# A change to a kernel

A Trainium2 kernel in raw Bass. Each change is traced through the code before it is run; then its result is given, and at the end why.

## The inputs

From the reference program:

~~~python
D_MODEL = 1024
BATCH = 1
SEQ = 256
DEPTH = 2
EPS = 1e-6
D_FF = -(-8 * D_MODEL // (3 * 256)) * 256
POOL_WINDOWS = (2, 4, 8, 16)
POOL_WIDTH = D_MODEL // 2
POOL_GROUP = POOL_WIDTH // len(POOL_WINDOWS)
HGRN_HEADS = 4
HGRN_DK = 128
HGRN_DV = (D_MODEL // 2) // HGRN_HEADS
HGRN_CHUNK = 64
HGRN_KW = HGRN_HEADS * HGRN_DK
HGRN_VW = HGRN_HEADS * HGRN_DV
HYB_IN = POOL_WIDTH + 2 * HGRN_KW + 2 * HGRN_VW
HYB_OUT = POOL_WIDTH + HGRN_VW
DIL_GROUPS = ((128, 1), (512, 4), (2048, 16))
ATT_HEADS_PER_GROUP = 8
ATT_HEAD_DIM = 64
ATT_GROUP_WIDTH = ATT_HEADS_PER_GROUP * ATT_HEAD_DIM
N_ATT_HEADS = len(DIL_GROUPS) * ATT_HEADS_PER_GROUP
ATT_QKV = 3 * len(DIL_GROUPS) * ATT_GROUP_WIDTH
ATT_OUT = ATT_GROUP_WIDTH
REL_BUCKETS = 32
REL_MAX_DIST = 2048
N_HYB = (DEPTH + 1) // 2
N_ATT = DEPTH // 2
HEAD_DIM = 128
BLOCK = 128
GRID_W = 64
NEG_INF = -1e30
RET_HEADS = D_MODEL // 256
RET_DK = 128
RET_DV = 256
RET_CHUNK = 128
RET_THETA = 10000.0
SWA_KV_HEADS = 2
def setup_inputs(seed=0):
    out = dict(first_inputs(seed))
    for name, value in second_inputs(seed + 1).items():
        if name != "x":
            out[name + "_2"] = value
    return out
def setup_inputs(seed=0):
    import zlib
    import numpy as np
    out = dict(_drawn_inputs(seed))
    spreads = {}
    factors = {'ret_norm_2': 4.264,
     'swa_q_norm_2': 8.0,
     'swa_k_norm_2': 8.0,
     'swa_sink_2': 8.0,
     'ax_q_norm_2': 8.0,
     'ax_k_norm_2': 8.0}
    for name, (base, spread) in spreads.items():
        noise = np.random.default_rng([zlib.crc32(name.encode()), seed]).standard_normal(out[name].shape)
        drawn = base * np.exp(spread * noise) if base else spread * noise
        out[name] = __import__('jax').numpy.asarray(drawn.astype(out[name].dtype))
    for name, factor in factors.items():
        out[name] = (out[name] * factor).astype(out[name].dtype)
    return out
~~~

## The kernel

This version passes the check below. Parts that the changes do not touch are left out, as marked.

~~~python
from contextlib import ExitStack
import concourse.bass as bass
from concourse import mybir
F32 = mybir.dt.float32
F32R = mybir.dt.float32r
ALU = mybir.AluOpType
ACT = mybir.ActivationFunctionType
AX = mybir.AxisListType.X
P = 128
S = 256
D = 1024
KD = D // P
# ... lines 13 to 23 left out
DG, DH, DE = 3, 8, 64
DIL_SCALE = DE ** -0.5
HEAD_SCALE = P ** -0.5
VLEN_DIL, VLEN_SWA = 384, 512
PHASES = [("hyb_in", 10), ("hyb_out", 4), ("ffn0", 3 * NG1), ("qkv", 18), ("att_out", 2), ("ffn1", 3 * NG1),
          ("even_in", 18), ("even_out", 8), ("mlp0", 2 * NG2), ("odd_in", 6), ("odd_out", 4), ("mlp1", 2 * NG2)]
FIRST, _n = {}, 0
ADA_FIRST = 8
for _name, _k in PHASES:
    FIRST[_name] = _n
# ... lines 34 to 36 left out
BLOCK0 = {"hyb_in": 0, "qkv": 5, "even_in": 14, "odd_in": 23}
# ... lines 38 to 45 left out
cols_in const_in wrow_in0 wrow_in1 grow_in sil_c ada_in0 ada_in1 ada_step ada_used ada_pe cols_sum gates_sum gates_ready x_in
raw_in0 raw_in1 raw_in2 raw_in3 raw_in4 raw_in5 hi_ready lo_ready pe_used y_bank
ssq_y mean_y root_y y_gated x_ready ssq_x mean_x root_x xn_ready mod_ready turned h32_ready hhi_ready hlo_ready
proj_free
# ... lines 50 to 52 left out
sig_ready hg_prep hg_scores hg_masked hg_merged hg_step hg_copied hg_o hg_sq hg_ssq hg_r hg_ln hg_fin hyb_hi hyb_lo
vec_dil vec_dil_c vec_out vec_swa
# ... lines 55 to 58 left out
out_done dve_step act_step one_ready
""".split()
def program(nc, t):
    with ExitStack() as ctx:
# ... lines 63 to 68 left out
        ps = ctx.enter_context(nc.psum_tensor("ps", [P, 8, 512], F32))
# ... lines 70 to 73 left out
        x = sb(ctx, "x", [P, 2, D])
# ... lines 75 to 78 left out
        ones = sb(ctx, "ones", [P, P])
# ... lines 80 to 83 left out
        small = sb(ctx, "small", [P, 6, 16])
        with ExitStack() as first:
            ada_ring = sb(first, "ada_ring", [P, 2, 4, 512])
            acc_a = sb(first, "acc_a", [P, 6 * 512])
            gg = sb(first, "gg", [P, 2, D])
            grow = sb(first, "grow", [P, D])
            with ExitStack() as r:
                xn1 = sb(r, "xn1", [P, 2, D])
                h321 = sb(r, "h321", [P, 2, 512])
                vtab = sb(r, "vtab", [33, 24 + 8])
                voh = sb(r, "voh", [33, 3 * VLEN_DIL + VLEN_SWA])
                vrow = sb(r, "vrow", [8, 3 * VLEN_DIL + VLEN_SWA])
# ... lines 96 to 105 left out
                bandqk = sb(r, "bandqk", [P, 2048])
# ... lines 107 to 114 left out
            with ExitStack() as r:
                f2 = sb(r, "f2", [P, 24, S])
                tok2 = sb(r, "tok2", [P, 2, 1536])
                dbias = sb(r, "dbias", [P, 3, DG, S])
                prob2 = sb(r, "prob2", [P, 2, 9 * P])
                pt2 = sb(r, "pt2", [P, 9 * P])
        with ExitStack() as r:
            xn2 = sb(r, "xn2", [P, 2, D])
# ... lines 123 to 190 left out
        def xn_of(j):
            return (xn1, h321) if j < 4 else (xn2, h322)
        def slot(n):
            return (n + ADA_FIRST) % RAW
        def in_count(n):
            return 16 * ((n + ADA_FIRST) // RAW + 1)
        def hgrn_level(lv):
            m = 2 ** lv // 2
            bufs = [(bandqk[:, 0:1024], bandqk[:, 1024:2048]),
                    (pooled[:, :, :].rearrange("p a b -> p (a b)"), sq1[:, :, :].rearrange("p a b -> p (a b)"))]
            cur, nxt = [[a.rearrange("p (b two m) -> p b two m", two=2, m=m) for a in bufs[(lv + i + 1) % 2]]
                        for i in range(2)]
            return cur, nxt, 1024 // (2 * m)
# ... lines 204 to 210 stand in the diff
            return pooled[:, :, :].rearrange("p a b -> p (a b)"), sq1[:, :, :].rearrange("p a b -> p (a b)")
        def src_cols(w, col0, kh):
            return w[kh * 512:(kh + 1) * 512, bass.ds(col0, 512)].rearrange("(k p) n -> p k n", p=P), 4
        def src_up(w, col0):
            return w[:, bass.ds(col0, GW)].rearrange("(k p) n -> p k n", p=P), 8
# ... lines 216 to 219 left out
        HYB = [("A", 0, 0), ("B", 1024, 4), ("B", 512, 0), ("A", 1536, 512), ("B", 2048, 8)]
# ... lines 221 to 228 left out
        def _(sp):
            def load(n, it, src):
                ap, k = src
                if n >= RAW:
                    sp.wait_ge(s["lo_ready"], 2 * (n - RAW) + 2 + 12 * it)
                elif n + ADA_FIRST >= RAW:
                    sp.wait_ge(s["ada_used"], n + ADA_FIRST - RAW + 1)
                    sp.wait_ge(s["ada_pe"], n + ADA_FIRST - RAW + 1)
                dst = raw[:, slot(n), :].rearrange("p (k n) -> p k n", k=k)
                sp.dma_start(dst, ap).then_inc(raw_in[slot(n)], 16)
            def proj(n, w, blocks, it=0, step=0):
                for b, (_, col0, _) in enumerate(blocks):
                    for kh in range(2):
                        load(n + 2 * b + kh, it, src_cols(w, col0 + step * it, kh))
            def swiglu(n, layer):
# ... lines 244 to 246 left out
                with sp.Fori(0, (NG1 - 1) // 2) as i:
# ... lines 248 to 252 left out
            def mlp(n, layer, iters):
                wi, wo = up2[layer], down2[layer]
                load(n, 0, src_up(wi, 0))
                with sp.Fori(0, iters) as i:
                    for j in range(3):
                        load(n + 1 + 2 * j, i, src_up(wi, (3 * i + j + 1) * GW))
                        load(n + 2 + 2 * j, i, src_down(wo, (3 * i + j) * GW))
                for g in range(3 * iters, NG2):
                    if g + 1 < NG2:
                        load(n + 1 + 2 * g, 0, src_up(wi, (g + 1) * GW))
# ... lines 263 to 268 stand in the diff
            swiglu(FIRST["ffn0"], 0)
            proj(FIRST["qkv"], t["att_w_qkv"][0], QKV_A)
            with sp.Fori(0, 2) as i:
                proj(FIRST["qkv"] + 6, t["att_w_qkv"][0], QKV_B, i, 1536)
            for c in range(2):
                load(FIRST["att_out"] + c, 0, src_down(t["att_w_out"][0], c * 2 * P))
            swiglu(FIRST["ffn1"], 1)
            proj(FIRST["even_in"], t["w_in_even_2"][0], EVEN)
# ... lines 277 to 279 left out
            proj(FIRST["odd_in"], t["w_in_odd_2"][0], ODD)
# ... lines 281 to 283 left out
            for i in range(4):
                tt, c = i // 2, slice((i % 2) * 512, (i % 2 + 1) * 512)
                sp.wait_ge(s["x_ready"], 4 * 7 + i + 1)
                sp.dma_start(t["out"][0, tt * P:(tt + 1) * P, c], x[:, tt, c]).then_inc(s["out_done"], 16)
            sp.wait_ge(s["out_done"], 64)
        @block.gpsimd
        def _(pool):
            def ada_blocks(first, blocks):
                for i, (j, n) in enumerate(blocks):
                    b = first + i
                    for kh in range(2):
                        if b:
                            pool.wait_ge(s["ada_step"], 8 * (b - 1) + 4 * (kh + 1))
                        src, _ = src_cols(t["ada_w"][j // 2, j % 2], n, kh)
                        pool.dma_start(ada_ring[:, kh, :, :], src).then_inc(ada_in[kh], 16)
            def bias_row(j):
                pool.dma_start(gg[:, j % 2, :], row_of(t["ada_b"][j // 2, j % 2, 2 * D:], D)) \
                    .then_inc(s[f"wrow_in{j % 2}"], 16)
            def gain_row(j):
                if j:
                    pool.wait_ge(s["gates_ready"], j)
                pool.dma_start(grow[:, :], row_of(t["norm_post"][j // 2, j % 2], D)).then_inc(s["grow_in"], 16)
            SHIFT_SCALE, GATE = [0, 512, 1024, 1536], [2048, 2560]
            pool.wait_ge(s["ada_used"], ADA_FIRST)
# ... lines 308 to 325 left out
            for h in range(DH):
                if h >= 3:
                    pool.wait_ge(s["dl_bias"], 2 * (h - 2))
                src = bass.AP(t["vec_dil"].tensor, t["vec_dil"].offset + h * VLEN_DIL,
                              [[1, P], [DH * VLEN_DIL, DG], [1, S]])
# ... lines 331 to 348 left out
        def _(act):
            A = nc.scalar
            def split(H, it=0):
                if isinstance(it, int) and H >= HALVES:
                    return
                n, h = H // 2, H % 2
                if h == 0:
                    act.wait_ge(raw_in[slot(n)], in_count(n) + 16 * it)
                if H >= 4:
                    act.wait_ge(s["pe_used"], H - 3 + 12 * it)
                A.copy(whi[:, H % 4, :], raw[:, slot(n), h * HALF:(h + 1) * HALF]).then_inc(s["hi_ready"], 1)
            def evac(b, done, kind, dst, f, tok, it=0, per=0):
                act.wait_ge(s["pe_used"], done + 12 * it)
                pair = 2 * (b % 3)
                if kind == "B":
                    out = f[:, bass.ds(dst + per * it, 4), :].rearrange("p a b -> p (a b)")
                    A.copy(out, flat(pair)).then_inc(s["proj_free"], 1)
                elif kind == "A":
                    A.copy(tok[:, :, dst:dst + 512], ps[:, pair:pair + 2, :]).then_inc(s["proj_free"], 1)
                else:
                    A.copy(f[:, dst[0]:dst[0] + 2, :].rearrange("p a b -> p (a b)"), ps[:, pair, :])
                    A.copy(tok[:, :, dst[1]:dst[1] + 256], ps[:, pair + 1, :].rearrange("p (a b) -> p a b", a=2)) \
                        .then_inc(s["proj_free"], 1)
            def proj(name, blocks, f, tok, at=0, it=0, per=0):
                for b, (kind, _, dst) in enumerate(blocks):
                    for q in range(4):
                        split(2 * (FIRST[name] + 2 * (at + b)) + 4 + q, it)
                    evac(BLOCK0[name] + at + b, 2 * FIRST[name] + 4 * (at + b + 1), kind, dst, f, tok, it, per)
            def rest_of(name, nloads):
                for q in range(2 * nloads - 2):
                    split(2 * FIRST[name] + 4 + q)
            def rsqrt(dst, src, scale, sem_ln, n_ln, sem_r):
                A.activation(dst, src, ACT.Ln, bias=eps[:, 0:1], scale=scale).then_inc(sem_ln, 1)
                act.wait_ge(sem_ln, n_ln)
                A.activation(dst, dst, ACT.Exp, scale=-0.5).then_inc(sem_r, 1)
# ... lines 384 to 386 left out
            eps = small[:, 5, 0:1]
# ... lines 388 to 393 left out
            def square_x(j, i):
                c = slice((i % 2) * 512, (i % 2 + 1) * 512)
                act.wait_ge(s["x_ready"], 4 * (j - 1) + i + 1) if j else act.wait_ge(s["x_in"], 16)
                A.activation(xn_of(j)[0][:, i // 2, c], x[:, i // 2, c], ACT.Square,
                             accum_out=stat[:, 4 + i:5 + i]).then_inc(s["ssq_x"], 1)
            def root(dst, half, total, sem_mean, n, sem_root):
                act.wait_ge(s[sem_mean], n)
                small_n[0] += 1
                A.activation(dst, half, ACT.Ln, bias=total, scale=1.0 / D).then_inc(s["act_step"], 1)
                act.wait_ge(s["act_step"], small_n[0])
                A.activation(dst, dst, ACT.Exp, scale=-0.5).then_inc(s[sem_root], 1)
            def root_y(p, tt):
                act.wait_ge(s["ssq_y"], 4 * p + 2 * tt + 2)
                root(small[:, 5, 1 + tt:2 + tt], stat[:, 2 * tt + 1:2 * tt + 2], small[:, 5, 5 + tt:6 + tt],
                     "mean_y", 2 * p + tt + 1, "root_y")
            def root_x(j, tt):
                act.wait_ge(s["ssq_x"], 4 * j + 2 * tt + 2)
                root(small[:, 5, 3 + tt:4 + tt], stat[:, 5 + 2 * tt:6 + 2 * tt], small[:, 5, 7 + tt:8 + tt],
                     "mean_x", 2 * j + tt + 1, "root_x")
            def norms(j):
# ... lines 414 to 424 left out
                root_x(j, 0)
                square_x(j, 2)
                square_x(j, 3)
                root_x(j, 1)
            def pre(j):
                if j < 4:
                    act.wait_ge(s["mod_ready"], j + 1)
                for k in range(KD):
# ... lines 433 to 435 left out
                    elif j < 4:
# ... lines 437 to 439 left out
                        A.activation(h32_slot(j, k), turned_ps(j, k), ACT.Identity, bias=shcol[:, j, k:k + 1],
                                     scale=scol[:, j, k:k + 1])
                        A.activation(hhi[:, k, :], turned_ps(j, k), ACT.Identity, bias=shcol[:, j, k:k + 1],
                                     scale=scol[:, j, k:k + 1]).then_inc(s["hhi_ready"], 1)
                    else:
                        act.wait_ge(s["turned"], 8 * j + bank_last(j, k) + 1)
                        A.activation(hhi[:, k, :], turned_ps(j, k), ACT.Copy,
                                     scale=scol[:, j, k:k + 1]).then_inc(s["hhi_ready"], 1)
                    for H in splits_after(j, k):
                        split(H)
            def swiglu(n, call):
                H0, G = 2 * n, NG1 * call
                def body(g, it=0, before=range(2), after=range(2, 6)):
# ... lines 453 to 455 left out
                    for q in before:
                        split(H0 + 8 + 6 * g + q, it)
# ... lines 458 to 463 left out
                    for q in after:
                        split(H0 + 8 + 6 * g + q, it)
                tables(SILU)
                for q in range(4):
                    split(H0 + 4 + q)
# ... lines 469 to 476 left out
            def mlp(n, call, iters):
                H0, G = 2 * n, NG2 * call
                def body(g, it=0, splits=range(4)):
# ... lines 480 to 487 left out
                    for q in splits:
                        split(H0 + 6 + 4 * g + q, it)
                for q in range(2):
                    split(H0 + 4 + q)
# ... lines 492 to 494 left out
                    for g in range(3):
                        body(g, i)
                for g in range(3 * iters, NG2):
                    body(g, 0, SPLITS.get(g, range(4)))
            act.dma_start(cols[:, :], t["cols"]).then_inc(s["cols_in"], 16)
# ... lines 500 to 506 stand in the diff
            act.wait_ge(s["one_ready"], 1)
            for g in range(3):
                act.wait_ge(s["vec_dil"], g + 1)
                A.copy(vrow[:, g * VLEN_DIL:(g + 1) * VLEN_DIL], ps[0:8, 4 + g, 0:VLEN_DIL]).then_inc(s["vec_dil_c"], 1)
            act.wait_ge(s["vec_dil"], 4)
            A.copy(vrow[:, 3 * VLEN_DIL:], ps[0:8, 7, :]).then_inc(s["vec_dil_c"], 1)
            act.wait_ge(s["vec_dil_c"], 4)
            act.dma_start(t["vec_dil"].rearrange("g h n -> h g n"),
# ... lines 515 to 520 stand in the diff
            A.activation(stat[:, 12:16], stat[:, 8:12], ACT.Exp).then_inc(s["lb_act"], 1)
            act.wait_ge(s["vec_out"], 32)
            act.dma_start(masks[:, :, :], t["masks"]).then_inc(s["band_in"], 16)
            act.dma_start(bandqk[:, :], t["band"]).then_inc(s["band_in"], 16)
            act.dma_start(poolw[:, :, :], t["pool_w"][0].rearrange("g c d -> c g d")).then_inc(s["band_in"], 16)
            fl = f1[:, :, :].rearrange("p a b -> p (a b)")
            for b in range(3):
                proj("hyb_in", HYB[b:b + 1], f1, tok1, b)
                if b == 1:
                    act.wait_ge(s["proj_free"], 2)
                    A.activation(sq1[:, :, :].rearrange("p a b -> p (a b)"), fl[:, 1024:2048], ACT.Sigmoid,
                                 scale=-1.0).then_inc(s["sig_ready"], 1)
                    act.wait_ge(s["sig_ready"], 1)
                    A.activation(fl[:, 1024:2048], fl[:, 1024:2048], ACT.Sigmoid).then_inc(s["sig_ready"], 1)
# ... lines 535 to 537 left out
            act.wait_ge(s["proj_free"], 3)
            A.activation(fl[:, 0:1024], fl[:, 0:1024], ACT.Silu).then_inc(s["sig_ready"], 1)
            act.wait_ge(s["pool_y"], 1)
            for g in range(4):
                A.activation(y1[:, g, :], ps[:, 6 + g // 2, (g % 2) * S:(g % 2 + 1) * S], ACT.Copy,
                             scale=col("pool_scale", g)).then_inc(s["pool_yc"], 1)
            def level_copies(lv):
                (q4, k4), (qn, kn), _ = hgrn_level(lv)
                act.wait_ge(s["hg_prep"], 2)
# ... lines 547 to 561 left out
            for i in range(8):
# ... lines 563 to 566 left out
                if i == 4:
                    evac(3, 2 * FIRST["hyb_in"] + 16, "A", 512, f1, tok1)
                if i < 7:
                    split(2 * FIRST["hyb_in"] + 16 + i)
            evac(4, 2 * FIRST["hyb_in"] + 20, "B", 8, f1, tok1)
# ... lines 572 to 577 left out
            act.wait_ge(s["proj_free"], 5)
            A.activation(fl[:, 2048:3072], fl[:, 2048:3072], ACT.Silu).then_inc(s["sig_ready"], 1)
            tables(LN_EXP)
            split(2 * FIRST["hyb_in"] + 23)
# ... lines 582 to 599 left out
            proj("qkv", QKV_A, f2, tok2)
            with act.Fori(0, 2) as i:
                proj("qkv", QKV_B, f2, tok2, 3, i, 12)
            def dl_exp(h):
                for tt, a, n in ((1, 0, 768), (0, 768, 384)):
                    k = 2 * h + 1 - tt
                    act.wait_ge(s["dl_z"], k + 1)
                    A.activation(prob2[:, h % 2, a:a + n], prob2[:, h % 2, a:a + n], ACT.Exp,
                                 bias=small[:, 0, k:k + 1], accum_out=small[:, 1, k:k + 1]).then_inc(s["dl_e"], 1)
# ... lines 609 to 628 left out
            for b in range(9):
                proj("even_in", EVEN[b:b + 1], f3, tok3, b)
# ... lines 631 to 641 left out
                if b == 5:
                    act.wait_ge(s["proj_free"], 20)
                    A.activation(f3l[:, 2048:4096], f3l[:, 2048:4096], ACT.Silu).then_inc(s["rt_sig"], 1)
                    tables(LN_EXP)
            act.wait_ge(s["proj_free"], 23)
# ... lines 647 to 692 left out
            def soft(call, with_bias):
                base = 8 * call
                def e(h):
                    k = base + h
                    act.wait_ge(s["sw_z"], k + 1)
                    for u in range(2):
                        src = prob3[:, h % 3, u * S:(u + 1) * S] if with_bias else ps[:, h % 2, u * S:(u + 1) * S]
                        ins = A.activation(prob3[:, h % 3, u * S:(u + 1) * S], src, ACT.Exp,
                                           bias=small[:, 0, 2 * h + u:2 * h + u + 1],
                                           scale=1.0 if with_bias else HEAD_SCALE,
                                           accum_out=small[:, 1, 2 * h + u:2 * h + u + 1])
                        ins.then_inc(s["sw_e"], 1)
                    if with_bias:
                        A.activation(small[:, 3, 2 * h:2 * h + 2], small[:, 2, 2 * h:2 * h + 2], ACT.Exp) \
# ... lines 707 to 729 left out
            proj("odd_in", ODD, f3, tok3)
            act.wait_ge(s["proj_free"], 26)
# ... lines 732 to 745 left out
        def _(dve):
# ... lines 747 to 752 left out
            def split(H, it=0):
                if isinstance(it, int) and H >= HALVES:
                    return
                n, h = H // 2, H % 2
                dve.wait_ge(s["hi_ready"], H + 1 + 12 * it)
                V.tensor_tensor(wlo[:, H % 4, :], raw[:, slot(n), h * HALF:(h + 1) * HALF],
                                whi[:, H % 4, :].bitcast(F32), ALU.subtract).then_inc(s["lo_ready"], 1)
            def ada_item(acc, b, n, k, it=0):
                kh, kk = k // 4, k % 4
                if kk == 0:
                    dve.wait_ge(ada_in[kh], 16 * (b + 1) + 32 * it)
                out = acc[:, bass.ds(n, 512)]
                if k == 0:
                    ins = V.tensor_scalar(out, ada_ring[:, kh, kk, :], sc[:, k:k + 1], None, ALU.mult)
                else:
                    dve.wait_ge(s["ada_step"], 8 * b + k + 16 * it)
                    ins = V.scalar_tensor_tensor(out=out, in0=ada_ring[:, kh, kk, :], scalar=sc[:, k:k + 1],
                                                 in1=out, op0=ALU.mult, op1=ALU.add)
                ins.then_inc(s["ada_step"], 1)
            def ada_part(acc, b, n, kh, it=0):
                for kk in range(4):
                    ada_item(acc, b, n, 4 * kh + kk, it)
            def ada_first(a):
                dve.wait_ge(raw_in[a % RAW], 16 * (a // RAW + 1))
                mine = [kk for kk in range(4) if kk not in ada_direct(a)]
                for kk in mine:
                    k, w = 4 * (a % 2) + kk, raw[:, a % RAW, kk * 512:(kk + 1) * 512]
                    out = acc_a[:, (a // 2) * 512:(a // 2 + 1) * 512]
# ... lines 781 to 789 left out
            def ada_block(acc, b, n):
                for kh in range(2):
                    ada_part(acc, b, n, kh)
# ... lines 793 to 806 left out
            r_y, r_x = small[:, 5, 1:3], small[:, 5, 3:5]
            def cols_of(i):
                return slice((i % 2) * 512, (i % 2 + 1) * 512)
            def mean_y(p, tt):
                dve.wait_ge(s["ssq_y"], 4 * p + 2 * tt + 1)
                V.tensor_scalar(small[:, 5, 5 + tt:6 + tt], stat[:, 2 * tt:2 * tt + 1], 1.0 / D, EPS, ALU.mult,
                                ALU.add).then_inc(s["mean_y"], 1)
            def mean_x(j, tt):
                dve.wait_ge(s["ssq_x"], 4 * j + 2 * tt + 1)
                V.tensor_scalar(small[:, 5, 7 + tt:8 + tt], stat[:, 4 + 2 * tt:5 + 2 * tt], 1.0 / D, EPS, ALU.mult,
                                ALU.add).then_inc(s["mean_x"], 1)
# ... lines 818 to 834 left out
            def scaled_x(j, tt, lo, hi):
                dve.wait_ge(s["root_x"], 2 * j + tt + 1)
                V.tensor_scalar(xn_of(j)[0][:, tt, lo:hi], x[:, tt, lo:hi], r_x[:, tt:tt + 1], None, ALU.mult) \
                    .then_inc(s["xn_ready"], 1)
            def renew(j, bank=None):
                p = j - 1
                if j in (1, 2, 3, 4):
                    dve.wait_ge(s["gates_ready"], p + 1)
                    gate_y(p, 0)
                    gate_y(p, 1)
                    mean_y(p, 0)
                    update_x(p, 0)
                    gate_y(p, 2)
                    mean_y(p, 1)
                    gate_y(p, 3)
                    mean_x(j, 0)
                    update_x(p, 1)
                    if bank is not None:
                        mod_cols(j, bank)
                elif j:
                    add_y(p, 0)
                    add_y(p, 1)
# ... lines 857 to 864 stand in the diff
                scaled_x(j, 1, 256, D)
            def pre(j):
                def shifted(k):
                    dve.wait_ge(s["turned"], 8 * j + bank_last(j, k) + 1)
                    if k >= 4:
                        dve.wait_ge(s["hlo_ready"], 8 * j + k - 3)
# ... lines 871 to 874 left out
                for k in range(KD):
                    lo = hlo[:, k, :]
                    hi = hhi[:, k, :].bitcast(F32)
                    if j < 4:
                        dve.wait_ge(s["hhi_ready"], 8 * j + k + 1)
                        V.tensor_tensor(lo, h32_slot(j, k), hi, ALU.subtract).then_inc(s["hlo_ready"], 1)
                        if k % 2 == 0 and k + 3 < KD:
                            shifted(k + 3)
                    else:
                        dve.wait_ge(s["hhi_ready"], 8 * j + bank_last(j, k) + 1)
                        V.scalar_tensor_tensor(out=lo, in0=turned_ps(j, k), scalar=scol[:, j, k:k + 1], in1=hi,
                                               op0=ALU.mult, op1=ALU.subtract).then_inc(s["hlo_ready"], 1)
                    for H in splits_after(j, k):
                        split(H)
            def proj(name, blocks, at=0, it=0):
                for b in range(len(blocks)):
                    for q in range(4):
                        split(2 * (FIRST[name] + 2 * (at + b)) + 4 + q, it)
            def rest_of(name, nloads):
                for q in range(2 * nloads - 2):
                    split(2 * FIRST[name] + 4 + q)
            def swiglu(n, call, modulations=False):
                H0, G = 2 * n, NG1 * call
                def body(g, it=0, before=range(2), after=range(2, 6), ada=None):
# ... lines 899 to 905 left out
                    if ada:
                        ada_part(*ada, 0, it)
                    split_some(g, it, after[:2])
                    if ada:
                        ada_part(*ada, 1, it)
                    split_some(g, it, after[2:])
                def split_some(g, it, qs):
                    for q in qs:
                        split(H0 + 8 + 6 * g + q, it)
                for q in range(4):
                    split(H0 + 4 + q)
                if modulations:
                    body(0, ada=(acc_b, 6, 0))
                    body(1, ada=(acc_b, 7, 512))
                    with dve.Fori(1, 4) as i:
                        body(0, i, ada=(acc_a, 6, (i - 1) * 1024))
                        body(1, i, ada=(acc_a, 7, (i - 1) * 1024 + 512))
# ... lines 923 to 929 left out
            def mlp(n, call, iters):
                H0, G = 2 * n, NG2 * call
                def body(g, it=0, splits=range(4)):
# ... lines 933 to 935 left out
                    for q in splits:
                        split(H0 + 6 + 4 * g + q, it)
                for q in range(2):
                    split(H0 + 4 + q)
# ... lines 940 to 944 left out
            V.memset(ones[:, :], 1.0)
            V.memset(shcol[:, :, :], 0.0)
            V.memset(small[:, 5, :], EPS).then_inc(s["one_ready"], 1)
            dve.wait_ge(s["cols_in"], 16)
            dve.wait_ge(s["one_ready"], 1)
            V.tensor_copy(scol[:, 4:8, :].rearrange("p a b -> p (a b)"), col("g_two", 0, 32))
            V.tensor_tensor(stat[:, 8:12], col("lb", 0, 4), col("lb", 0, 4), ALU.subtract).then_inc(s["lb_step"], 1)
# ... lines 952 to 958 stand in the diff
            split(0)
            pre(0)
            lbt = small[:, 4, :]
            dve.wait_ge(s["lb_act"], 1)
            link(V.reciprocal(lbt[:, 0:4], stat[:, 12:16]))
            link(V.tensor_tensor(lbt[:, 4:8], stat[:, 12:16], lbt[:, 0:4], ALU.mult))
# ... lines 965 to 969 left out
            proj("hyb_in", HYB[0:1], 0)
            ada_block(acc_a, 0, 0)
            proj("hyb_in", HYB[1:2], 1)
            ada_block(acc_a, 1, 512)
            dve.wait_ge(s["sig_ready"], 2)
            dve.wait_ge(s["pool_d"], 1)
            for h in range(HL):
                a = h * S
                V.tensor_scalar(KR[:, a:a + S], sq1[:, h, :], lbt[:, 4 + h:5 + h], None, ALU.mult)
                ins = V.tensor_scalar(fl[:, 1024 + a:1024 + a + S], fl[:, 1024 + a:1024 + a + S],
# ... lines 980 to 987 stand in the diff
            tot = [fl[:, 1024:2048], tot2[:, :]]
            def merge(lv):
                dve.wait_ge(s["hg_scores"], lv + 1)
                if lv:
                    dve.wait_ge(s["hg_masked"], lv)
# ... lines 993 to 995 left out
            def level(lv):
                (q4, k4), (qn, kn), nb = hgrn_level(lv)
                m = 2 ** lv // 2
                if lv == 1:
                    dve.wait_ge(s["hg_prep"], 2)
# ... lines 1001 to 1009 left out
                tot.reverse()
            for i in range(8):
                if i:
                    level(i)
                if 0 <= i - 1 < 5:
# ... lines 1015 to 1021 stand in the diff
            ada_block(acc_a, 4, 512 * 4)
            split(2 * FIRST["hyb_in"] + 23)
            dve.wait_ge(s["sig_ready"], 4)
            for c in range(2):
                yv = y1[:, 4 + 2 * c:6 + 2 * c, :].rearrange("p a b -> p (a b)")
                dve.wait_ge(s["hg_r"], c + 1)
# ... lines 1028 to 1035 left out
            for q in range(2):
                split(2 * FIRST["hyb_out"] + 4 + q)
            ada_block(acc_a, 5, 512 * 5)
            for q in range(2, 4):
                split(2 * FIRST["hyb_out"] + 4 + q)
            mod_gate(0, 2)
            for q in range(4, 6):
                split(2 * FIRST["hyb_out"] + 4 + q)
            renew(1, 0)
# ... lines 1045 to 1047 left out
            renew(2, 1)
            pre(2)
            mod_gate(2, 2)
            for b in range(9):
                proj("qkv", (QKV_A + QKV_B * 2)[b:b + 1], b)
                if b < 6:
                    ada_block(acc_a, 14 + b, 512 * b)
            items = ((1, 0, 768), (0, 768, 384))
            def dl_scores(h):
                dve.wait_ge(bias_in[h % 3], 16 * (h // 3 + 1))
                for tt, a, n in items:
# ... lines 1059 to 1062 left out
                    w = n // DG
                    src = (flat(0) if tt else ps[:, 2, :])[:, 0:n].rearrange("p (g s) -> p g s", g=DG)
# ... lines 1065 to 1067 left out
                    V.scalar_tensor_tensor(out=out.rearrange("p (g s) -> p g s", g=DG), in0=src, scalar=DIL_SCALE,
# ... lines 1069 to 1071 left out
                    V.tensor_reduce(small[:, 0, k:k + 1], out, AX, ALU.max, negate=True).then_inc(s["dl_z"], 1)
            def dl_norm(h):
                for tt, a, n in items:
                    k = 2 * h + 1 - tt
                    dve.wait_ge(s["dl_e"], k + 1)
                    link(V.reciprocal(small[:, 2, k:k + 1], small[:, 1, k:k + 1]))
                    V.tensor_scalar(prob2[:, h % 2, a:a + n], prob2[:, h % 2, a:a + n], small[:, 2, k:k + 1], None,
# ... lines 1079 to 1090 left out
            renew(3, 0)
            pre(3)
            swiglu(FIRST["ffn1"], 1)
            renew(4)
# ... lines 1095 to 1107 left out
            for b in range(9):
                proj("even_in", EVEN[b:b + 1], b)
# ... lines 1110 to 1162 left out
            def head_lo_part(call, i, chunks, v0):
                dve.wait_ge(s["qkv_hi"], 6 * call + i + 1)
                if i < 5:
                    c = slice(chunks[i], chunks[i] + 512)
                    f, lo, hi = f3l[:, c], f3r[:, :, :].rearrange("p a b -> p (a b)")[:, c], qkhi[:, i, :]
                else:
                    f, lo, hi = tok3[:, :, v0:v0 + 256], tok3r[:, :, v0:v0 + 256], vhi[:, :, :]
                V.tensor_tensor(lo, f, hi.bitcast(F32), ALU.subtract).then_inc(s["qkv_lo"], 1)
# ... lines 1171 to 1180 left out
            def soft(call, with_bias):
# ... lines 1182 to 1189 left out
                def z(h):
# ... lines 1191 to 1195 left out
                    if with_bias:
# ... lines 1197 to 1202 left out
                        link(V.tensor_reduce(small[:, 4, 2 * h:2 * h + 2], p.rearrange("p (u s) -> p u s", u=2), AX,
                                             ALU.max))
                        link(V.tensor_scalar(small[:, 0, 2 * h:2 * h + 2], small[:, 4, 2 * h:2 * h + 2],
                                             sinkt[:, h:h + 1], -1.0, ALU.max, ALU.mult))
                        V.tensor_scalar(small[:, 2, 2 * h:2 * h + 2], small[:, 0, 2 * h:2 * h + 2],
                                        sinkt[:, h:h + 1], None, ALU.add).then_inc(s["sw_z"], 1)
                    else:
                        link(V.tensor_reduce(small[:, 4, 2 * h:2 * h + 2],
                                             ps[:, h % 2, :].rearrange("p (u s) -> p u s", u=2), AX, ALU.max))
                        V.tensor_scalar(small[:, 0, 2 * h:2 * h + 2], small[:, 4, 2 * h:2 * h + 2], -HEAD_SCALE, None,
                                        ALU.mult).then_inc(s["sw_z"], 1)
                def norm(h):
                    k = base + h
                    l = small[:, 1, 2 * h:2 * h + 2]
                    dve.wait_ge(s["sw_e"], 2 * k + 2)
                    if with_bias:
                        dve.wait_ge(s["sw_sink"], h + 1)
                        link(V.tensor_tensor(l, l, small[:, 3, 2 * h:2 * h + 2], ALU.add))
                    link(V.reciprocal(small[:, 4, 2 * h:2 * h + 2], l))
                    for u in range(2):
                        p = prob3[:, h % 3, u * S:(u + 1) * S]
                        ins = V.tensor_scalar(p, p, small[:, 4, 2 * h + u:2 * h + u + 1], None, ALU.mult)
# ... lines 1225 to 1245 left out
            renew(5)
            pre(5)
            mlp(FIRST["mlp0"], 0, 4)
            renew(6)
            pre(6)
            proj("odd_in", ODD)
# ... lines 1252 to 1265 left out
            renew(7)
# ... lines 1267 to 1271 left out
        def _(pe):
            def mm(out, lhsT, rhs, first=True, last=True):
                return pe.matmul(out, lhsT, rhs, start=first, stop=last, skip_group_check=True)
            def three(out, stat_hi, stat_lo, mov_hi, mov_lo, first, last):
                mm(out, stat_hi, mov_hi, first, False)
                mm(out, stat_hi, mov_lo, False, False)
                return mm(out, stat_lo, mov_hi, False, last)
            def keep_warm(n, bank):
                for _ in range(n):
                    mm(ps[:, bank, 0:P], ident[:, :], ident[:, :])
# ... lines 1282 to 1288 left out
            def proj(name, blocks, at=0, it=0, j=None):
                for i, (kind, _, _) in enumerate(blocks):
                    b = BLOCK0[name] + at + i
                    pair = 2 * (b % 3)
                    H0 = 2 * (FIRST[name] + 2 * (at + i))
                    if b >= 3:
                        pe.wait_ge(s["proj_free"], b - 2 + 3 * it)
                    for h in range(4):
                        proj_half(kind, pair, H0 + h, h, it, j if i == 0 else None)
# ... lines 1298 to 1352 left out
            def out_proj(name, n, yhi, ylo, at=0, first=True, last=True):
                for c in range(n):
                    H0, hi, lo = 2 * (FIRST[name] + at + c), yhi[:, 2 * c:2 * c + 2, :], ylo[:, 2 * c:2 * c + 2, :]
                    if last and c == n - 1:
                        last_down(H0, hi, lo)
                    else:
                        down(H0, 0, hi, lo, first and c == 0)
            def sum_cols(acc, n, bank, tiles=range(16), warm=None):
                for i in tiles:
                    if warm is not None and i % 4 == 3:
                        keep_warm(1, warm)
                    m = mm(ps[:, bank, i:i + 1], acc[:, n + i * P:n + (i + 1) * P], ones[:, 0:1])
                m.then_inc(s["cols_sum"], 1)
            def sum_gates(acc, n, bank):
                for nh in range(2):
                    m = mm(ps[:, bank + nh, :], ones[:, :], acc[:, n + nh * 512:n + (nh + 1) * 512])
                m.then_inc(s["gates_sum"], 1)
            def turn(j, warm=0):
                xn, _ = xn_of(j)
                keep_warm(warm, {1: 1, 2: 0, 3: 1, 4: 0}.get(j, 3))
                for tt in range(2):
                    for k in range(KD):
                        if k == 0 or tt == 1 and k == 2:
                            pe.wait_ge(s["xn_ready"], 3 * j + 1 + tt + k // 2)
# ... lines 1377 to 1404 left out
            def mlp(n, call, j, iters):
                H0, G = 2 * n, NG2 * call
                def body(g, it=0):
# ... lines 1408 to 1413 left out
                    hi, lo = hid_c(hidhi2, g % 3), hid_c(hidlo2, g % 3)
                    if last:
                        last_down(H0 + 2 + 4 * g, hi, lo)
                    else:
                        down(H0 + 4 + 4 * g, it, hi, lo, isinstance(it, int) and g == 0)
# ... lines 1419 to 1422 left out
                    for g in range(3):
                        body(g, i)
                for g in range(3 * iters, NG2):
                    body(g)
            def add_cols(nb):
                pe.wait_ge(s["ada_used"], 2 * nb + 2)
# ... lines 1429 to 1442 stand in the diff
                    for i in range(4):
                        c = 4 * (a // 2) + i
# ... lines 1445 to 1460 stand in the diff
            for g in range(4):
                for i in range(2):
                    m = mm(ps[:, 6 + g // 2, (g % 2) * S:(g % 2 + 1) * S], tok1[:, i, g * P:(g + 1) * P],
                           bandqk[:, (i * 4 + g) * S:(i * 4 + g + 1) * S], i == 0, i == 1)
            m.then_inc(s["pool_d"], 1)
            proj("hyb_in", HYB[2:3], 2)
            qs = f1[:, 0:4, :].rearrange("p a b -> p (a b)")
            def level_scores(lv):
# ... lines 1469 to 1477 stand in the diff
                elif lv > 1:
                    pe.wait_ge(s["hg_masked"], lv - 1)
                if lv > 1:
                    pe.wait_ge(s["hg_step"], lv - 1)
                    pe.wait_ge(s["hg_copied"], lv - 1)
                for c in range(2 * HL):
                    cs = slice(c * P, (c + 1) * P)
                    m = mm(ps[:, bank + c // 4, (c % 4) * P:(c % 4 + 1) * P], KR[:, cs], (QG if lv else qs)[:, cs])
                m.then_inc(s["hg_scores"], 1)
            for i in range(8):
                b = 3 + i // 4
                if i % 4 == 0:
                    pe.wait_ge(s["proj_free"], b - 2)
                proj_half(HYB[b][0], 2 * (b % 3), 2 * FIRST["hyb_in"] + 12 + i, i % 4)
                if i == 0:
                    pe.wait_ge(s["pool_dc"], 1)
                    for g in range(4):
                        m = mm(ps[:, 6 + g // 2, (g % 2) * S:(g % 2 + 1) * S], poolw[:, g, :], pooled[:, g, :])
# ... lines 1496 to 1498 left out
            pe.wait_ge(s["proj_free"], 5)
            pe.wait_ge(s["hg_step"], NM - 1)
            pe.wait_ge(s["hg_copied"], NM - 1)
            for h in range(HL):
                m = mm(ps[:, 2, h * P:(h + 1) * P], KR[:, h * S:h * S + P], QG[:, h * S + P:(h + 1) * S])
# ... lines 1504 to 1506 left out
            for h in range(HL):
                vcols = slice(512 + h * P, 512 + (h + 1) * P)
                b, c0 = h // 2, (h % 2) * S
                mm(ps[:, b, c0:c0 + P], tok1[:, 0, vcols], att1[:, 2 * h, :])
                mm(ps[:, b, c0 + P:c0 + S], tok1[:, 0, vcols], att1o[:, h, :], True, False)
                m = mm(ps[:, b, c0 + P:c0 + S], tok1[:, 1, vcols], att1[:, 2 * h + 1, :], False, True)
                if h % 2:
                    m.then_inc(s["hg_o"], 1)
            for c in range(2):
                pe.wait_ge(s["hg_sq"], c + 1)
                mm(ps[:, 2 + c, :], ones[:, :], sq1[:, 2 * c:2 * c + 2, :].rearrange("p a b -> p (a b)")) \
# ... lines 1518 to 1522 left out
            sum_gates(acc_a, 0, 2)
# ... lines 1524 to 1526 left out
            sum_cols(acc_a, 2 * 512, 0, warm=1)
            turn(1)
            swiglu(FIRST["ffn0"], 0, 1)
            sum_cols(acc_a, 0, 1)
            pe.wait_ge(s["gates_ready"], 2)
            sum_gates(acc_a, 4 * 512, 2)
            turn(2)
            proj("qkv", QKV_A, 0, j=2)
            with pe.Fori(0, 2) as i:
                proj("qkv", QKV_B, 3, i)
            pe.wait_ge(s["proj_free"], 14)
            def dl_scores(h):
                r = slice((h % 2) * DE, (h % 2 + 1) * DE)
                for tt in (1, 0):
# ... lines 1541 to 1543 left out
                    for g in range(DG):
                        w = (tt + 1) * P
                        out = ps[:, g // 2, (g % 2) * S:(g % 2 + 1) * S] if tt else ps[:, 2, g * P:(g + 1) * P]
                        m = mm(out, f2[r, 4 * g + h // 2, tt * P:(tt + 1) * P], f2[r, 12 + 4 * g + h // 2, 0:w])
                    m.then_inc(s["dl_s"], 1)
            def dl_turn(h):
                for tt in (1, 0):
# ... lines 1551 to 1553 left out
                    keep_warm(2, 3 if tt else 5)
# ... lines 1555 to 1561 left out
            def dl_pv(h):
# ... lines 1563 to 1565 left out
                for g in range(DG):
                    v = slice(g * 512 + h * DE, g * 512 + (h + 1) * DE)
                    for st in range(2):
                        mm(ps[rows, b, c0 + P:c0 + S], tok2[:, st, v], pt2[:, (2 * g + st) * P:(2 * g + st + 1) * P],
                           g == 0 and st == 0, g == DG - 1 and st == 1)
                for g in range(DG):
                    v = slice(g * 512 + h * DE, g * 512 + (h + 1) * DE)
                    m = mm(ps[rows, b, c0:c0 + P], tok2[:, 0, v], pt2[:, 768 + g * P:768 + (g + 1) * P],
                           g == 0, g == DG - 1)
# ... lines 1575 to 1585 left out
            sum_gates(acc_a, 4 * 512, 2)
            pe.wait_ge(s["dl_ylo"], 1)
            out_proj("att_out", 2, hhi, hlo)
            sum_cols(acc_a, 0, 0, warm=1)
# ... lines 1590 to 1593 left out
            def rotate(first, chunks, normed):
                for i, c0 in enumerate(chunks):
# ... lines 1596 to 1600 left out
                    mm(ps[:, rot_bank(k), :], rotm[:, :], f3l[:, c0:c0 + 512]).then_inc(s["rp_rot"], 1)
            def head_norms(first, chunks):
                for i in range(len(chunks)):
# ... lines 1604 to 1607 left out
                    mm(ps[:, 6 + k % 2, :], ones[:, :], sq3[:, k % 2, :]).then_inc(s["nr_ssq"], 1)
            proj("even_in", EVEN[0:3], 0, j=4)
            pe.wait_ge(s["even_in"], 16 * 5)
            pe.wait_ge(s["proj_free"], 16)
            rotate(0, [0, 512], 0)
            proj("even_in", EVEN[3:4], 3)
            rotate(2, [1024, 1536], 0)
            proj("even_in", EVEN[4:], 4)
            pe.wait_ge(s["rp_done"], 4)
            pe.wait_ge(s["proj_free"], 23)
            def ret_scores(h):
                if h >= 2:
                    pe.wait_ge(s["rt_p"], h - 1)
                for i in range(2):
                    m = mm(ps[:, h % 2, i * S:(i + 1) * S], f3[:, 4 + h, i * P:(i + 1) * P], f3[:, h, :])
                m.then_inc(s["rt_s"], 1)
            def ret_out(h):
                pe.wait_ge(s["rt_p"], h + 1)
                for c in range(2):
                    for i in range(2):
                        m = mm(ps[:, RET_BANK[h], c * S:(c + 1) * S], tok3[:, i, h * S + c * P:h * S + (c + 1) * P],
                               prob3[:, h % 2, i * S:(i + 1) * S], i == 0, i == 1)
                m.then_inc(s["rt_o"], 1)
            def ret_sums(h):
# ... lines 1632 to 1634 left out
                for c in range(2):
                    m = mm(ps[:, 4 + h % 2, 0:S], ones[:, :], sq3[:, h % 2, c * S:(c + 1) * S], c == 0, c == 1)
# ... lines 1637 to 1647 left out
            def soft(call, q0, k0, v0, with_bias):
# ... lines 1649 to 1664 left out
                def turned(h):
# ... lines 1666 to 1668 left out
                    keep_warm(3, 2 + h % 2)
# ... lines 1670 to 1703 left out
            proj("odd_in", ODD, j=6)
            pe.wait_ge(s["proj_free"], 26)
# ... lines 1706 to 1717 left out
def constants():
# ... lines 1719 to 1731 left out
    voh = np.zeros((33, 3 * VLEN_DIL + VLEN_SWA), f)
    voh[32] = NEG
    rel = 127 - np.arange(VLEN_DIL)
# ... lines 1735 to 1738 left out
    for g, (win, dil) in enumerate(((128, 1), (512, 4), (2048, 16))):
        ok = (dist >= 0) & (dist % dil == 0) & (dist // dil <= win // dil) & (dist < S)
        i = np.nonzero(ok)[0]
        voh[bucket[i], g * VLEN_DIL + i] = 1
        voh[32, g * VLEN_DIL + i] = 0
# ... lines 1744 to 1749 left out
    voh[bucket[i], 3 * VLEN_DIL + i] = 1
    voh[32, 3 * VLEN_DIL + i] = 0
    out["voh"] = voh
# ... lines 1753 to 1771 left out
def layout(v):
# ... lines 1773 to 1776 left out
    b = np.asarray(v["ada_b"]).reshape(4, 3, D)
# ... lines 1778 to 1786 left out
    vtab = np.concatenate([tables, np.ones((1, 32), tables.dtype)], 0)
    return {"cols": np.ascontiguousarray(cols), "vtab": np.ascontiguousarray(vtab)}
# ... lines 1789 to 1791 left out
def kernel(**inputs):
# ... lines 1793 to 1802 left out
    t["out"] = nc.dram_tensor("out", (1, S, D), F32, kind="ExternalOutput").ap()
    t["vec_dil"] = nc.dram_tensor("vec_dil", (DG, DH, VLEN_DIL), F32).ap()
# ... lines 1805 to 1808 left out
~~~

## The check

Each version is built for the chip and then run in the instruction-level simulator with its race detector on. The run must end, and the outputs must be finite and agree with the reference within bounds. A version can fail by a data race, a semaphore race, a deadlock, NaN or inf, wrong values, a read of memory that it has not written, or a refusal by the build. The simulator fills memory that was never written with NaN and refuses most reads of bytes that still belong to an earlier tile.

## Change 1, to the kernel above

~~~diff
--- before.py
+++ after.py
@@ -204,7 +204,7 @@
         def hgrn_bank(lv):
             return 0 if lv == NM - 1 else 4 + 2 * (lv % 2)
         def ada_direct(a):
-            return (3,) if a < ADA_FIRST - 1 else (2, 3)
+            return (3,)
         def hgrn_factors(lv):
             if lv % 2 or lv == 0:
                 return bandqk[:, 0:1024], bandqk[:, 1024:2048]
@@ -263,6 +263,8 @@
                     load(n + min(2 + 2 * g, 2 * NG2 - 1), 0, src_down(wo, g * GW))
             for a in range(ADA_FIRST):
                 load(a - ADA_FIRST, 0, src_cols(t["ada_w"][0, 0], (a // 2) * 512, a % 2))
+                if a == 3:
+                    sp.dma_start(x[:, :, :], t["x"][0].rearrange("(t p) n -> p t n", p=P)).then_inc(s["x_in"], 16)
             proj(FIRST["hyb_in"], t["hyb_w_in"][0], HYB)
             for c in range(4):
                 load(FIRST["hyb_out"] + c, 0, src_down(t["hyb_w_out"][0], c * 2 * P))
@@ -500,7 +502,6 @@
             act.dma_start(ident[:, :], t["ident"]).then_inc(s["const_in"], 16)
             act.dma_start(vtab[:, :], t["vtab"]).then_inc(s["const_in"], 16)
             act.dma_start(voh[:, :], t["voh"]).then_inc(s["const_in"], 16)
-            act.dma_start(x[:, :, :], t["x"][0].rearrange("(t p) n -> p t n", p=P)).then_inc(s["x_in"], 16)
             act.wait_ge(s["cols_in"], 16)
             A.activation(sc[:, :], col("c", 0, 8), ACT.Silu).then_inc(s["sil_c"], 1)
             tables(LN_EXP)
@@ -515,6 +516,11 @@
                           vrow[:, 0:3 * VLEN_DIL].rearrange("h (g n) -> h g n", g=3)).then_inc(s["vec_out"], 16)
             act.dma_start(t["vec_swa"], vrow[:, 3 * VLEN_DIL:]).then_inc(s["vec_out"], 16)
             norms(0)
+            for tt, lo, hi in ((0, 0, D), (1, 0, 256), (1, 256, D)):
+                act.wait_ge(s["root_x"], tt + 1)
+                act.wait_ge(s["ssq_x"], 2 * tt + 2)
+                A.activation(xn1[:, tt, lo:hi], x[:, tt, lo:hi], ACT.Copy,
+                             scale=small[:, 5, 3 + tt:4 + tt]).then_inc(s["xn_ready"], 1)
             split(0)
             pre(0)
             act.wait_ge(s["lb_step"], 1)
@@ -857,8 +863,6 @@
                     mean_x(j, 0)
                     add_y(p, 2)
                     add_y(p, 3)
-                else:
-                    mean_x(j, 0)
                 scaled_x(j, 0, 0, D)
                 mean_x(j, 1)
                 scaled_x(j, 1, 0, 256)
@@ -952,7 +956,8 @@
             dve.wait_ge(s["sil_c"], 1)
             for a in range(4):
                 ada_first(a)
-            renew(0)
+            mean_x(0, 0)
+            mean_x(0, 1)
             for a in range(4, ADA_FIRST):
                 ada_first(a)
             mod_cols(0, 0)
@@ -980,8 +985,10 @@
                                       lbt[:, 4 + h:5 + h], lbt[:, h:h + 1], ALU.mult, ALU.add)
             ins.then_inc(s["hg_prep"], 1)
             link(V.memset(att1[:, :, :], 0.0))
-            proj("hyb_in", HYB[2:3], 2)
-            ada_block(acc_a, 2, 512 * 2)
+            for q in range(4):
+                split(2 * (FIRST["hyb_in"] + 4) + 4 + q)
+                if q == 1:
+                    ada_part(acc_a, 2, 512 * 2, 0)
             dve.wait_ge(s["hg_prep"], 1)
             dve.wait_ge(s["sig_ready"], 3)
             V.tensor_tensor(QG, fl[:, 0:1024], fl[:, 1024:2048], ALU.mult).then_inc(s["hg_prep"], 1)
@@ -1015,7 +1022,9 @@
                     merge(i - 1)
                 if i < 7:
                     split(2 * FIRST["hyb_in"] + 16 + i)
-                ada_item(acc_a, 3, 512 * 3, i)
+                for q in range(i, i + 1) if i < 6 else range(3 * i - 12, 3 * i - 9):
+                    b, k = (q + 20) // 8, (q + 20) % 8
+                    ada_item(acc_a, b, 512 * b, k)
             dve.wait_ge(s["hyb_hi"], 1)
             V.tensor_tensor(hlo[:, 0:4, :], y1[:, 0:4, :], hhi[:, 0:4, :].bitcast(F32), ALU.subtract) \
                 .then_inc(s["hyb_lo"], 1)
@@ -1429,14 +1438,10 @@
                 for i in range(4 * nb, 4 * nb + 4):
                     m = mm(ps[:, 0, i:i + 1], acc_a[:, i * P:(i + 1) * P], ones[:, 0:1], False, True)
                 m.then_inc(s["cols_sum"], 1)
-            pe.wait_ge(s["const_in"], 48)
-            pe.wait_ge(s["one_ready"], 1)
-            for g in range(DG):
-                mm(ps[0:8, 4 + g, 0:VLEN_DIL], vtab[:, 8 * g:8 * g + 8], voh[:, g * VLEN_DIL:(g + 1) * VLEN_DIL]) \
-                    .then_inc(s["vec_dil"], 1)
-            mm(ps[0:8, 7, :], vtab[:, 24:32], voh[:, 3 * VLEN_DIL:]).then_inc(s["vec_dil"], 1)
-            pe.wait_ge(s["sil_c"], 1)
-            for a in range(ADA_FIRST):
+            def warm_ones(n):
+                for _ in range(n):
+                    mm(ps[:, 1, 0:P], ones[:, :], ones[:, :])
+            def ada_cols(a):
                 pe.wait_ge(raw_in[a % RAW], 16 * (a // RAW + 1))
                 for kk in ada_direct(a):
                     k = 4 * (a % 2) + kk
@@ -1445,16 +1450,29 @@
                         m = mm(ps[:, 0, c:c + 1], raw[:, a % RAW, kk * 512 + i * P:kk * 512 + (i + 1) * P],
                                sc[:, k:k + 1], a == 0 and i == 0, False)
                 m.then_inc(s["ada_pe"], 1)
-                if a == 4:
-                    add_cols(0)
-                    add_cols(1)
+            pe.wait_ge(s["one_ready"], 1)
+            warm_ones(24)
+            pe.wait_ge(s["sil_c"], 1)
+            ada_cols(0)
+            warm_ones(8)
+            pe.wait_ge(s["const_in"], 48)
+            for g in range(DG):
+                mm(ps[0:8, 4 + g, 0:VLEN_DIL], vtab[:, 8 * g:8 * g + 8], voh[:, g * VLEN_DIL:(g + 1) * VLEN_DIL]) \
+                    .then_inc(s["vec_dil"], 1)
+            mm(ps[0:8, 7, :], vtab[:, 24:32], voh[:, 3 * VLEN_DIL:]).then_inc(s["vec_dil"], 1)
+            for a in range(1, ADA_FIRST):
+                ada_cols(a)
+                warm_ones(6)
+                if a in (3, 5):
+                    add_cols(a // 2 - 1)
                 if a == 5:
                     pe.wait_ge(s["vec_dil_c"], 4)
                     turn(0)
-                if a == 6:
-                    add_cols(2)
+                    warm_ones(6)
+            add_cols(2)
+            warm_ones(6)
             add_cols(3)
-            keep_warm(5, 1)
+            warm_ones(8)
             proj("hyb_in", HYB[0:2], j=0)
             pe.wait_ge(s["proj_free"], 1)
             pe.wait_ge(s["band_in"], 48)
@@ -1469,9 +1487,10 @@
                 QG, KR = hgrn_factors(lv)
                 bank = hgrn_bank(lv)
                 if lv == 0:
+                    pe.wait_ge(s["hg_prep"], 1)
+                    pe.wait_ge(s["sig_ready"], 3)
+                if lv == 1:
                     pe.wait_ge(s["hg_prep"], 2)
-                    pe.wait_ge(s["proj_free"], 3)
-                if lv == 1:
                     pe.wait_ge(s["pool_yc"], 4)
                 if lv == NM - 1:
                     pe.wait_ge(s["proj_free"], 4)
~~~

### Trace

1. Hunks in order.
   - `ada_direct` returns `(3,)` for every a, so a=7 gives kk=2 back to DVE.
   - The `x` load (`x_in`) moves from the ACT queue to SP, after load a=3.
   - ACT performs the j=0 scaling into `xn1`, three increments of `xn_ready`.
   - `renew` loses its j=0 branch, and DVE calls `mean_x(0,0)` and `mean_x(0,1)` directly.
   - DVE spreads ada block 2's second half and block 3 over the level loop.
   - PE start: `warm_ones` in bank 1, `ada_cols(0)` before the `vec_dil` matmuls in banks 4 to 7, `add_cols` in bank 0 moved.
   - `level_scores(0)` waits `hg_prep` 1 and `sig_ready` 3 instead of `hg_prep` 2 and `proj_free` 3.

2. `ada_direct(7)`. PE walks `for kk in ada_direct(a)` and DVE `mine = [kk ... not in ada_direct(a)]`, so both sides follow one function: PE takes kk=3, DVE 0, 1, 2. For a=7, k=6 is now summed into acc_a columns 1536 to 2047, which `add_cols(3)` folds in after `ada_used` 8. The end of `ada_first` is left out, but a=1 to 6 already had three items, so a=7 takes their shape. No term is lost or doubled.

3. `x` on SP. Can SP stall before issuing it? Loads a=0..3 have n+8 below RAW=6 (`raw_in0` to `raw_in5`), so no wait applies before the DMA. Loads 6 and 7 wait for `ada_used` and `ada_pe` 1 and 2, and those come from `ada_first(0..1)` and `ada_cols(0..1)`, which need only the first loads and `sil_c`. ACT's first read is `square_x(0,i)` with `act.wait_ge(s["x_in"], 16)`, the full DMA count; one DMA uses that semaphore.

4. Means and roots. DVE `mean_x(0,0)` waits `ssq_x` 1, `mean_x(0,1)` waits 3. ACT's `root_x(0,0)` needs `ssq_x` 2 and `mean_x` 1, then `square_x(0,2)` and `(0,3)` raise `ssq_x` to 4, then `root_x(0,1)` needs `mean_x` 2. DVE's second mean is released by the third square, which itself needs only the first mean. There is no cycle. The opening of `norms` is left out, but its j=0 squares 0 and 1 must be what raises `ssq_x` to 2.

5. ACT scaling. Trips: (tt=0, 0:1024) waits `root_x` 1 and `ssq_x` 2; (1, 0:256) and (1, 256:1024) wait `root_x` 2 and `ssq_x` 4. Both semaphores are raised on completion by the producing activations, so the scale operand and the overwritten Square output are settled. The [P,1] scale on a Copy is the form already used for `hhi`. `xn_ready` reaches 1, 2, 3; `turn(0)` waits 1 for tt=0, 2 at tt=1 k=0, and 3 at k=2, where column 256 starts. The ranges match.

6. Does `xn_ready` now have two unordered incrementers? DVE's first increment is in `renew(1)`, after `pre(0)`, where DVE waits on `hhi_ready` or `turned`; both follow PE's `turn(0)`, which waited for all three ACT increments. The value 4 therefore cannot come before 3. The same chain orders ACT's read of `x` ahead of DVE's `update_x(0, ...)`. The removed `else` in `renew` belonged only to j=0, and `renew(0)` is no longer called.

7. PE start. `warm_ones` reads `ones`, memset on DVE before the memset that raises `one_ready`; the wait precedes `warm_ones(24)`, and the VectorE queue is strict FIFO by the Trainium skill's tensor engine page, with DRAIN holding the next start until the pipe empties. F32 `ones` as both operands is legal; the output is 128 fp32 columns, inside bank 1. `ada_cols(0)` reads `sc` after `sil_c` 1 and `raw` after `raw_in`. `vtab`, `voh` and `ident` follow `const_in` 48, which still precedes `turn(0)`.

8. Can the warm-up damage a live accumulation? The bank 0 group is begun only by `a == 0 and i == 0`. The Trainium skill's PSUM page says a first matmul clears the written bits of its own 2 KiB bank, so starts in bank 1 and banks 4 to 7 leave bank 0 alone. Columns 0..3 take a=0 and 1, then `add_cols(0)` at a=3; columns 4..7 take a=2 and 3, then `add_cols(1)` at a=5. Groups 2 and 3 follow the loop, after a=4..7. Every fold comes after its direct terms and adds.

9. Is bank 1 read by anyone at that time? The turned banks are left out, but the removed `keep_warm(5, 1)` wrote bank 1 after `turn(0)` with the turned data still being read, which would have overwritten that data if bank 1 held it; before that point bank 1 has no reader in the printed lines. `proj` block 0 reuses banks 0 and 1 on PE itself.

10. PE wait cycles. At a=5 PE waits `vec_dil_c` 4 and `xn_ready`. ACT's vec copies need `vec_dil` 4, issued by PE after `ada_cols(0)`; ACT's `sil_c` precedes those copies. DVE's `ada_used` 4 precedes the mean calls. `add_cols(1)` needs exactly 4, and `add_cols(2)` and `(3)` need 6 and 8, after the means. SP's slot 0 refill needs count 1. All progress.

11. Ada items. Block 2: the k=0..3 part runs after q=1, with `ada_in[0]` 48, `ada_step` reaching 20. In the loop i=0 gives q=0, (20//8, 20%8) = block 2, k=4, waiting `ada_in[1]` 48 and step 20; i=3 gives k=7; i=4 gives block 3, k=0, waiting `ada_in[0]` 64; i=5 k=1; i=6 q=6,7,8 give k=2,3,4; i=7 q=9,10,11 give k=5,6,7. Twelve items complete 32 steps, so `ada_block(acc_a, 4, ...)` starts at its expected count. Pool's block 3 loads require steps 20 and 24, reached at q=1 of the splits and at i=3, before their data is needed. The four splits keep indices 2*(FIRST+4)+4+q, same as `proj` at 2.

12. `level_scores(0)`. Operands are KR and `qs` (`QG if lv else qs`). KR is complete at `hg_prep` 1, raised by the last DVE instruction of that loop. `qs` is fl[:, 0:1024], Silu'd in place by ACT with the third `sig_ready`. Bank 4 and 5 belonged to proj block 2 (pair 4): does dropping `proj_free` 3 lose its evacuation? ACT runs `act.wait_ge(s["proj_free"], 3)` immediately before that Silu, so `sig_ready` 3 implies it.

13. DVE meanwhile writes QG into bandqk[:, 0:1024] while PE reads bandqk[:, 1024:2048] and fl[:, 0:1024]; DVE only reads the latter. The band matmuls that used bandqk are behind `pool_d`. Level 1 is first to read QG, and waits `hg_prep` 2 and `pool_yc` 4, covering banks 6 and 7. `level(1)` on DVE and `level_copies` on ACT keep their own `hg_prep` 2 waits; lines in between are left out and unaltered.

14. Weighing. The riskiest new access is `level_scores(0)` writing banks 4 and 5 without `proj_free` 3; ACT's wait ahead of the Silu closes it. The mixed owner of `xn_ready` is ordered through `turn(0)`. Counts agree in the moved ada work. What remains is unseen text in `mod_cols`, `turn` and `ada_first`. The forecast is a pass.

Verdict before the run: it passes the check (chance of passing: 86 in 100).

### Result

The version passed the check. It also gave the right result on a Trainium2 chip.

## Why change 1 passed

A near version failed with a data race:

~~~text
RaceCondition: Single-core race (core 0)
WRITE(bandqk) without proper synchronization with prior op READ(bandqk) which is PE instruction #447, but this WRITE is only synchronized with PE instructions through #410.
Prior Instruction I-5536 :  PE Matmult wait:S[pool_yc]>=4 out=[dt.float32@ps_set+3072:[[4096, 128], [1, 128]]] in=[dt.float32@bandqk_set:[[2048, 128], [1, 128]], dt.float32@bandqk_set+1024:[[2048, 128], [1, 128]]] start_tensor_calc=True stop_tensor_calc=True tile_size=(128, 128) tile_position=(0, 0) 
[cut]
~~~

From that version to this one:

~~~diff
--- before.py
+++ after.py
@@ -1491,4 +1491,5 @@
                     pe.wait_ge(s["sig_ready"], 3)
                 if lv == 1:
+                    pe.wait_ge(s["hg_prep"], 2)
                     pe.wait_ge(s["pool_yc"], 4)
                 if lv == NM - 1:
~~~

The easiest place to break is the first read of `QG`. For levels 0 and 1, `hgrn_factors` returns `bandqk[:, 0:1024]` and `bandqk[:, 1024:2048]`. DVE fills the first half with `V.tensor_tensor(QG, fl[:, 0:1024], fl[:, 1024:2048], ALU.mult)`, which raises `hg_prep` to 2.

Before the change, `level_scores(0)` waited for that value, so every later level on the in-order PE was covered. Now level 0 waits only `hg_prep` 1 and `sig_ready` 3. That suffices there, because `(QG if lv else qs)` takes `qs`. Level 1 must then carry `pe.wait_ge(s["hg_prep"], 2)`, and it does.

The near version differs by that one line. Its message shows a PE matmul waiting on `pool_yc` >= 4 and reading `bandqk` at offsets 0 and 1024, which fits the first matmul of level 1. The racing WRITE is synchronized with PE only through #410, while the read is #447. The write is likely DVE's `QG` multiply; the message as printed does not name it. Code and message decide the rule: the wait must precede the first reader of what it publishes.

Banks 4 and 5 are also safe: ACT passes `act.wait_ge(s["proj_free"], 3)` before the Silu that raises `sig_ready` to 3.

The trace in hindsight. Step 13 decided it: level 1 "waits `hg_prep` 2 and `pool_yc` 4". Step 14 ranked the banks 4 and 5 access as riskiest; the near run failed on `QG` instead.

Step 3 is false in "need only the first loads and `sil_c`": `ada_cols(1)` also stands behind `one_ready` and `const_in` 48. Step 4's "needs only the first mean" omits `x_in` 16 and `ssq_x` 2. Step 7's "DRAIN holding the next start until the pipe empties" is not general: the Trainium skill's VectorE page lets an instruction that is not held start earlier, and denies that DRAIN makes data visible.

Steps 2, 4 and 9 rested on left-out lines of `ada_first`, `norms` and the turned banks. The pass reports no fault there.

To carry over. When a wait is weakened at one level of an in-order engine's loop because that level does not read the operand, check that the first later level that reads it carries the full wait.
